# A change to a kernel

A Trainium2 kernel in raw Bass. Each change is traced through the code before it is run; then its result is given, and at the end why.

## The inputs

From the reference program:

~~~python
D_MODEL = 1024
BATCH = 1
SEQ = 1024
DEPTH = 2
N_MIXERS = 2
N_RET_LAYERS = (DEPTH + N_MIXERS - 1) // N_MIXERS
N_NA_LAYERS = DEPTH // N_MIXERS
MIX_WIDTH = D_MODEL
MEM_LEN = 256
MEM_HEADS = 4
MEM_WIDTH = D_MODEL // 4
MEM_HEAD_DIM = MEM_WIDTH // MEM_HEADS
TOK_WIDTH = MIX_WIDTH - MEM_WIDTH
RET_HEADS = 6
RET_HEAD_DIM = TOK_WIDTH // RET_HEADS
RET_CHUNK = 128
RET_ROPE_BASE = 10000.0
GN_EPS = 1e-5
NA_HEADS = 12
NA_HEAD_DIM = TOK_WIDTH // NA_HEADS
GRID_W = 64
NA_WIN_R = 8
NA_WIN_C = 16
NA_QB = 16
NA_KB = 32
FFN_HIDDEN = ((8 * D_MODEL + 3 * 256 - 1) // (3 * 256)) * 256
EPS = 1e-6
kernel_name = "hybrid_retention_natten_memory_encoder"
_drawn_inputs = setup_inputs
def setup_inputs(seed: int = 0) -> dict:
    key = jax.random.key(seed)
    ks = jax.random.split(key, 16)
    f32 = jnp.float32
    x = jax.random.normal(ks[0], (BATCH, SEQ, D_MODEL), f32)
    mem = jax.random.normal(ks[1], (BATCH, MEM_LEN, D_MODEL), f32)
    norm_g = 1.0 + 0.02 * jax.random.normal(ks[2], (DEPTH, 4, D_MODEL), f32)
    mem_norm_g = 1.0 + 0.02 * jax.random.normal(ks[3], (D_MODEL,), f32)
    mem_w_kv = jax.random.normal(ks[4], (D_MODEL, 2 * MEM_WIDTH), f32) * D_MODEL ** -0.5
    ret_w_in = jax.random.normal(ks[5], (N_RET_LAYERS, D_MODEL, 4 * TOK_WIDTH + MEM_WIDTH), f32) * D_MODEL ** -0.5
    ret_w_out = jax.random.normal(ks[6], (N_RET_LAYERS, MIX_WIDTH, D_MODEL), f32) * MIX_WIDTH ** -0.5
    ret_gn_g = 1.0 + 0.02 * jax.random.normal(ks[7], (N_RET_LAYERS, TOK_WIDTH), f32)
    ret_gn_b = 0.02 * jax.random.normal(ks[8], (N_RET_LAYERS, TOK_WIDTH), f32)
    base = jnp.log(-jnp.log(1.0 - 2.0 ** (-5.0 - jnp.arange(RET_HEADS, dtype=f32))))
    ret_decay = base[None, None, :] + 0.05 * jax.random.normal(ks[9], (N_RET_LAYERS, 2, RET_HEADS), f32)
    na_w_in = jax.random.normal(ks[10], (N_NA_LAYERS, D_MODEL, 3 * TOK_WIDTH + MEM_WIDTH), f32) * D_MODEL ** -0.5
    na_w_out = jax.random.normal(ks[11], (N_NA_LAYERS, MIX_WIDTH, D_MODEL), f32) * MIX_WIDTH ** -0.5
    na_rpb = 0.1 * jax.random.normal(ks[12], (N_NA_LAYERS, NA_HEADS, 2 * NA_WIN_R - 1, 2 * NA_WIN_C - 1), f32)
    ffn_w_in = jax.random.normal(ks[13], (DEPTH, D_MODEL, 2 * FFN_HIDDEN), f32) * D_MODEL ** -0.5
    ffn_w_out = jax.random.normal(ks[14], (DEPTH, FFN_HIDDEN, D_MODEL), f32) * FFN_HIDDEN ** -0.5
    return {"x": x, "mem": mem, "norm_g": norm_g, "mem_norm_g": mem_norm_g, "mem_w_kv": mem_w_kv,
            "ret_w_in": ret_w_in, "ret_w_out": ret_w_out, "ret_gn_g": ret_gn_g, "ret_gn_b": ret_gn_b,
            "ret_decay": ret_decay, "na_w_in": na_w_in, "na_w_out": na_w_out, "na_rpb": na_rpb,
            "ffn_w_in": ffn_w_in, "ffn_w_out": ffn_w_out}
def setup_inputs(seed=0):
    import zlib
    import numpy as np
    out = dict(_drawn_inputs(seed))
    spreads = {}
    factors = {'mem_norm_g': 8.0, 'ret_gn_g': 12.435, 'ret_gn_b': 26.221, 'na_rpb': 25.409}
    for name, (base, spread) in spreads.items():
        noise = np.random.default_rng([zlib.crc32(name.encode()), seed]).standard_normal(out[name].shape)
        drawn = base * np.exp(spread * noise) if base else spread * noise
        out[name] = __import__('jax').numpy.asarray(drawn.astype(out[name].dtype))
    for name, factor in factors.items():
        out[name] = (out[name] * factor).astype(out[name].dtype)
    return out
~~~

## The kernel

This version passes the check below. Parts that the changes do not touch are left out, as marked.

~~~python
import numpy as np
from contextlib import ExitStack
import concourse.bass as bass
from concourse import mybir
P = 128
D = 1024
KD = D // P
SEQ = 1024
HALF = SEQ // 2
TT = HALF // P
MEM = 256
RH = 6
HP = 6
ROWS, GW = 16, 64
WR, WC = 8, 16
# ... lines 16 to 19 left out
QC, KC, KR = 32, 40, 9
OFFS = 2 * WR - 2
BIASW = KC + 8
V_ROWS = (0, 3, 6, 2, 5, 8, 4, 7, 10, 9, 12, 11, 14)
RPB_PAD = 64
# ... lines 25 to 34 left out
def unit_rows():
    rows, at = [], 0
    for count, times, phase in ((4, 1, "mem"), (4 * RH + 2, 1, "ret"), (KD, 2, "out"),
                                (3 * HP + 2, 1, "na"), (KD, 2, "out")):
        for _ in range(times):
            rows += list(range(at, at + count))
        at += count
    return rows
# ... lines 43 to 59 left out
def trunk_program(nc, wpack, w1, w2, x, mem, gains, gain_rows, gn, decay, rpb, ropes, decay_consts, na_masks, ident_c, out):
# ... lines 61 to 63 left out
    AX = mybir.AxisListType
# ... lines 65 to 74 left out
    KB = 1024
    base = (nc.sbuf_base + 31) // 32 * 32
    def at(name, shape, dt, off):
        return nc.alloc_sbuf_tensor_at(name, shape, dt, offset=base + off)
# ... lines 79 to 81 left out
    SM = 36 * KB
# ... lines 83 to 92 left out
    negmax = at("negmax", [P, 4, 2], F32, SM + 1920)
# ... lines 94 to 100 left out
    maxraw = at("maxraw", [P, 4, 2], F32, SM + 2400)
# ... lines 102 to 104 left out
    Z = SM + 3 * KB
    Y = at("Y", [P, TT, D], F32, Z)
# ... lines 107 to 113 left out
    X = Z + 38 * KB
    aT = at("aT", [P, 2, 2, KD, HALF], F32R, X)
    catf = at("catf", [P, KD, SEQ], F32, X)
    catT = at("catT", [P, 2, 2, KD, HALF], F32R, X + 32 * KB)
    OPS = at("OPS", [P, SLOTS, 2, HALF], F32R, 12 * KB)
    OPX = at("OPX", [P, 2, 2, HALF], F32R, X + 104 * KB)
    AOP = at("AOP", [P, 7, 2, 4, HALF], F32R, X)
    S3R = at("S3R", [P, 4, HALF], F32, X + 40 * KB)
    RAWA = at("RAWA", [P, 2, 4, HALF], F32, X + 48 * KB)
    RAWB = at("RAWB", [P, 4, HALF], F32, X + 64 * KB)
    S2R = at("S2R", [P, 4, HALF], F32, X + 72 * KB)
    S1R = at("S1R", [P, 4, HALF], F32, X + 88 * KB)
    TW = at("TW", [P, 4, HALF], F32, X + 112 * KB)
    s1 = at("s1", [P, HALF], F32, X + 120 * KB)
    u2 = at("u2", [P, HALF], F32, X + 122 * KB)
    up1 = at("up1", [P, HALF], F32, X + 124 * KB)
    sg0 = at("sg0", [P, HALF], F32, X + 126 * KB)
    sg1 = at("sg1", [P, HALF], F32, X + 128 * KB)
# ... lines 132 to 134 left out
    BW = at("BW", [P, 5, K2, HALF], F32, X)
    Y1 = at("Y1", [P, TT, D], F32, X + 112 * KB)
    Yb = at("Yb", [P, TT, D], F32, X + 96 * KB)
    W = X + 64 * KB
    W += 6 * KB
    bdK = at("bdK", [P, 2, 2 * MEM], F32, W + 53 * KB)
    memV = at("memV", [P, 2, 2 * P], F32, W + 57 * KB)
    MQ = at("MQ", [P, 2, SEQ], F32, Z + 16 * KB)
    SB = at("SB", [P, 3, 512], F32, Z + 24 * KB)
# ... lines 144 to 158 left out
    mvT = at("mvT", [P, 2, MEM], F32, W + 17 * KB)
    qpair = at("qpair", [P, 2, ROWS, 2 * QC], F32, W)
    TRswap = at("TRswap", [P, OFFS, BIASW], F32, W + 8 * KB)
    TB = at("TB", [P, 2, 2, OFFS, KC], F32, W + 16 * KB)
    nmask = at("nmask", [P, 2 * 2 * KC + KR], F32, W + 25 * KB)
    vTn = at("vTn", [P, 2, ROWS * KC], F32, W + 25 * KB + 768)
    TI = at("TI", [P, 2, 2, KR, KC], F32, W + 30 * KB + 768)
    Vc = at("Vc", [P, 2 * len(V_ROWS), P], F32, W + 36 * KB + 512)
    TR = at("TR", [P, OFFS, BIASW], F32, W + 49 * KB + 512)
    with ExitStack() as ctx:
        PS = ctx.enter_context(nc.psum_tensor("PS", [P, 8, 512], F32))
# ... lines 170 to 202 left out
        s_mm, s_add, s_exp, s_nrm, s_tr, pt_ev, pv, o_ev = (
            sem(n) for n in ("s_mm", "s_add", "s_exp", "s_nrm", "s_tr", "pt_ev", "pv", "o_ev"))
        vn_tr, vn_a, vn_d = sem("vn_tr"), sem("vn_a"), sem("vn_d")
        rpb_st, tb_ld, tb_m, tb_rdy, nmask_ld = (
            sem("rpb_st"), sem("tb_ld"), sem("tb_m"), sem("tb_rdy"), sem("nmask_ld"))
        d_own, p_own, a_own = sem("d_own"), sem("p_own"), sem("a_own")
# ... lines 209 to 239 left out
            return Hb[:, xi, :] if xi < 2 else Yb[:, xi - 2, :] if xi < 6 else Y[:, xi - 6, :]
        GAIN = [4, 0, 0, 1, 1, 2, 2, 3, 3]
        U_OUT = [U_OUT0, U_OUT1]
        U_IN = [U_RET, U_NA]
        N_IN = [4 * RH + 2, 3 * HP + 2]
        R_ROW = 32
        R_END = [16, R_ROW + HP * ROWS]
        RUN_A0 = (0, 16, 0, 0)
        RUN_A1 = (16, 16, 0, 8)
        def o_count(r):
            return r if r <= R_ROW else R_ROW + (r - R_ROW) // 4
        DIRECT = (7, 15)
        def stored(c):
            return 16 * len([b for b in range(c % 2, c + 1, 2) if b not in DIRECT])
        def unit_bank(n):
# ... lines 255 to 260 stand in the diff
            first = min(max(2 * j - WR // 2, 0), ROWS - WR)
            return first, WR if edge else KR, 2 * j, t % 2
        def chunks(t):
            first, n, _, w = window(t)
            return [(2 * V_ROWS.index(first + r) + w, KC * min(3, n - r)) for r in range(0, n, 3)]
        PIECES = 3 * KD
        AHEAD, EARLY = 3, 5
        def pieces_at(t, total, steps, early=0):
            left = total - early
            return range(early + left * t // steps, early + left * (t + 1) // steps) if t < steps else range(0)
        def units_done(t, total, steps, early=0):
            return [u for u in range(total // KD) if KD * u + KD - 1 in pieces_at(t, total, steps, early)]
        def steps(run):
            return run[1] + 3
        LAST = ROWS + 4
        def w_slot(n):
# ... lines 277 to 346 left out
        def _(sp):
# ... lines 348 to 412 left out
            def cat_back(l, th, tiles):
                cols = slice(HALF * th, HALF * th + HALF)
                sp.wait_ge(*USED[U_OUT[l] - 1])
                for k in tiles:
                    sp.wait_ge(oc_st[k % 2], stored(8 * l + k))
                    sp.dma_start(catf[:, k, cols], cat_dram[l, k, :, cols]).then_inc(cat_ld[th][k], 16)
# ... lines 419 to 463 left out
            def ffn(l):
                first = len(W1_EARLY)
                for m in range(first - 1, first + 1):
                    load_w1(l, m)
                for j in range(KH):
                    for m in (first + 2 * j + 1, first + 2 * j + 2):
# ... lines 470 to 521 left out
            for first in (0, RPB_PAD + rpb_n):
                sp.dma_start(bass.AP(rpb_dram, first, [[8, 8], [1, 8]]),
# ... lines 524 to 527 left out
            sp.dma_start(memkv_dram[:, 0:1024], bdK[:, :, :].rearrange("p a c -> p (a c)")).then_inc(mkv_st, 16)
# ... lines 529 to 548 left out
            def load_bias(hp):
                if hp:
                    sp.wait_ge(tb_rdy, hp)
                for g in range(2):
                    for p in range(2):
                        first = RPB_PAD + (2 * hp + g) * 465 + 31 * (1 - p) - 24
                        src = bass.AP(rpb_dram, first, [[1, QC], [31, OFFS], [1, BIASW]])
                        for half, dst in ((g, TR), (1 - g, TRswap)):
                            at_p = 2 * QC * half + QC * p
# ... lines 558 to 562 left out
            sp.dma_start(bdK[:, :, :].rearrange("p a c -> p (a c)"), memkv_dram[:, 0:1024]).then_inc(mkv_ld, 16)
# ... lines 564 to 588 left out
        def _(pool):
            done = [0]
            own = [0]
            def link(ins):
                own[0] += 1
                ins.then_inc(p_own, 1)
                pool.wait_ge(p_own, own[0])
# ... lines 596 to 603 left out
            def inv_rms(col, ready, need, signal):
                pool.wait_ge(ready, need)
                link(pool.tensor_scalar(msq[:, col:col + 1], sumsq[:, col:col + 1], 1.0, 1e-6, ALU.mult, ALU.add))
# ... lines 607 to 610 left out
            def post_factor(s, th, i):
# ... lines 612 to 617 left out
                link(pool.tensor_tensor(msq[:, N_T + e:N_T + e + 1], sumsq[:, N_T + e:N_T + e + 1],
                                        halfsq[:, col:col + 1], ALU.add))
                pool.tensor_tensor(rstd[:, N_T + e:N_T + e + 1], msq[:, N_T + e:N_T + e + 1], minus_half[:, 0:1], ALU.pow)\
                    .then_inc(post_rs, 1)
            def first_halves(s, th):
                col = half_sum(s, th, 0)
                pool.wait_ge(y_half, halves(s, th, TT - 1))
                link(pool.tensor_scalar(halfsq[:, col:col + TT], halfsq[:, col:col + TT], 1e-6, None, ALU.add))
# ... lines 626 to 639 left out
            def combine(l, j, p):
# ... lines 641 to 648 left out
                lo, hi = slice(0, HALF), slice(HALF, 2 * HALF)
# ... lines 650 to 721 left out
            pool.memset(bdK[:, :, :], 0.0).then_inc(zer, 1)
# ... lines 723 to 736 left out
            for h in range(RH + 1):
# ... lines 738 to 741 left out
                if h:
# ... lines 743 to 745 left out
                    for d in range(2):
                        ins = pool.tensor_tensor(qfb[:, d, :].rearrange("p (a c) -> p a c", a=8),
                                                 qT[:, (h - 1) % 2, :].rearrange("p (a c) -> p a c", a=8),
                                                 QD[:, d, h - 1:h, :].to_broadcast([P, 8, P]), ALU.mult)
# ... lines 750 to 752 left out
                    link(pool.tensor_scalar(gvar[:, :], mv[:, :, 1], 1.0, 1e-5, ALU.mult, ALU.add))
# ... lines 754 to 760 left out
            def mask_bias(hp):
                pool.wait_ge(tb_ld, 128 * (hp + 1))
                if hp >= 2:
                    pool.wait_ge(s_add, R_ROW + ROWS * (hp - 1))
                for w in range(2):
                    t = TB[:, hp % 2, w, :, :]
                    mul, add = (nmask[:, (2 * w + i) * KC:(2 * w + i + 1) * KC].rearrange("p (a c) -> p a c", a=1)
                                .to_broadcast([P, OFFS, KC]) for i in range(2))
                    link(pool.tensor_tensor(t, (TR, TRswap)[w][:, :, 8 - 8 * w:8 - 8 * w + KC], mul, ALU.mult))
                    link(pool.tensor_tensor(t, t, add, ALU.add))
                    rows = nmask[:, 4 * KC:4 * KC + KR].rearrange("p (a c) -> p a c", c=1).to_broadcast([P, KR, KC])
                    ins = pool.tensor_tensor(TI[:, hp % 2, w, :, :], t[:, 2:2 + KR, :], rows, ALU.add)
                    if w == 0:
                        link(ins)
                ins.then_inc(tb_rdy, 1)
# ... lines 776 to 785 left out
        def _(act):
# ... lines 787 to 799 left out
            def square(src, total, ready, need, signal):
# ... lines 801 to 805 left out
                act.activation(junk[n % 2][:, 0:src.shape[1]], src, ACT.Square, scale=1.0 / 32, accum_out=total).then_inc(signal, 1)
# ... lines 807 to 810 left out
            def turn(t, part=range(KD)):
                width = MEM if t == 0 else HALF
# ... lines 813 to 817 left out
                for k in part:
# ... lines 819 to 824 left out
                    bank = turn_bank(t, k)
                    dst = aT[:, th, 0, k, 0:width]
                    if t in (3, 7):
                        act.activation(RAWA[:, k // 4, k % 4, :], PS[:, bank, :], ACT.Copy, scale=gT[:, GAIN[t], k:k + 1])
                        dst = AOP[:, k // 4, 0, k % 4, :]
                    act.activation(dst, PS[:, bank, 0:width], ACT.Copy,
                                   scale=gT[:, GAIN[t], k:k + 1]).then_inc(a_hi, 1)
            def post_square(s, th, half, i):
                bank = PS[:, (D0[s // 2] if half else 4 - D0[s // 2]) + i, :]
                need = 16 * (s // 2) + 8 * th + 4 * half + i + 1
                if half:
                    square(bank, total(N_T + 8 * s + 4 * th + i), y_done, need, y_sq)
                else:
                    col = half_sum(s, th, i)
                    square(bank, halfsq[:, col:col + 1], y_done, need, y_half)
# ... lines 840 to 1002 left out
                        pre_square(s, 0, q - 62)
                    if 68 <= q < 72:
                        col = half_sum(s, 1, q - 68)
                        square(Y1[:, q - 68, HALF:D], halfsq[:, col:col + 1], g_ed, 24 * l + 17 + q - 68, y_half)
                    if 72 <= q < 76 and l == 0:
                        turn(5, (2 * q - 144, 2 * q - 143))
                if l == 0:
                    his(U_NA + 1)
                for i in range(TT):
                    square(Y1[:, i, 0:HALF], total(N_T + 8 * s + TT + i), g_ed, 24 * l + 21 + i, y_sq)
                if l == 0:
                    his(U_NA + 2)
                post_out(s, 1)
            def probs(r, is_mem):
                act.wait_ge(s_add, r + 1)
# ... lines 1018 to 1026 stand in the diff
                else:
                    keys = KC * window((r - R_ROW) % ROWS)[1]
                    act.activation(SB[:, r % 3, 0:keys], SB[:, r % 3, 0:keys], ACT.Exp, bias=negmax[:, r % 4, 0:1], scale=-1.0,
                                   accum_out=rowsum[:, r % 4, 0:1]).then_inc(s_exp, 1)
            def take_pt(r):
                act.wait_ge(s_tr, r + 1)
                if r >= 3:
                    act.wait_ge(pv, r - 2)
                if r < R_ROW:
                    parts = [(P, 0, 512)]
                elif window((r - R_ROW) % ROWS)[1] == KR:
                    parts = [(3 * KC, 0, 3 * P)]
                else:
                    parts = [(3 * KC, 0, 2 * P), (2 * KC, 2 * P, 3 * P)]
                for keys, c0, c1 in parts:
                    ins = act.activation(PT[0:keys, r % 3, c0:c1], PS[0:keys, banks(r)[1], c0:c1], ACT.Copy)
# ... lines 1043 to 1048 left out
            def mem_step(run, t):
                r0, tiles = run[:2]
                if t < tiles:
                    probs(r0 + t, True)
                if 0 <= t - 2 < tiles:
                    take_pt(r0 + t - 2)
# ... lines 1055 to 1077 left out
            act.activation(mvT[:, 0, :], PS[:, 0, 0:MEM], ACT.Copy).then_inc(ev_act, 1)
            act.wait_ge(w_used, 4)
            act.activation(mvT[:, 1, :], PS[:, 2, 0:MEM], ACT.Copy).then_inc(ev_act, 1)
# ... lines 1081 to 1086 left out
            take(U_RET, MQ[:, 0, :])
            his(U_RET + 4)
            take(U_RET + 1, MQ[:, 1, :])
# ... lines 1090 to 1122 left out
            for h in range(1, RH + 1):
# ... lines 1124 to 1155 left out
                for b in range(2):
                    ins = act.activation(PS[:, b, :], PS[:, b, :], ACT.Identity,
                                         scale=gnT[:, 0, g:g + 1], bias=gnT[:, 1, g:g + 1])
# ... lines 1159 to 1166 left out
            take(U_NA, MQ[:, 0, :])
            his(U_NA + 4)
            take(U_NA + 1, MQ[:, 1, :])
# ... lines 1170 to 1181 left out
            def take_query_value(hp, i):
# ... lines 1183 to 1186 left out
                if i == 2:
                    act.wait_ge(*USED[n])
                    for th in range(2):
                        for w in range(2):
                            first = (GW - KC) * w
                            ins = act.activation(
                                vTn[:, w, th * ROWS // 2 * KC:(th + 1) * ROWS // 2 * KC].rearrange("p (a c) -> p a c", c=KC),
                                PS[:, 2 * (n % 2) + th, :].rearrange("p (a c) -> p a c", c=GW)[:, :, first:first + KC],
# ... lines 1195 to 1200 left out
            for hp in range(1, HP + 1):
                for i, c in enumerate((0, 16)):
                    act.wait_ge(vn_tr, 4 * hp - 3 + 2 * i)
                    for b in range(2):
                        ins = act.activation(Vc[0:3 * KC, c + 4 * b:c + 4 * b + 4, :].rearrange("p a c -> p (a c)"),
                                             PS[0:3 * KC, 4 + b, :], ACT.Copy)
                    ins.then_inc(vn_a, 1)
                r0 = R_ROW + ROWS * (hp - 1)
# ... lines 1209 to 1211 left out
                for t in range(LAST):
                    if t < ROWS:
                        probs(r0 + t, False)
                    if 0 <= t - 2 < ROWS:
                        take_pt(r0 + t - 2)
# ... lines 1217 to 1226 left out
        def _(dve):
            own = [0]
            place = [None]
            def link(ins):
                own[0] += 1
                ins.then_inc(d_own, 1)
                dve.wait_ge(d_own, own[0])
            def pre(xi, src, dst):
                dve.wait_ge(pre_rs, xi + 1)
                dve.tensor_scalar(dst, src, rstd[:, xi:xi + 1], None, ALU.mult).then_inc(xs, 1)
            def turn(t, part=range(KD)):
                width = MEM if t == 0 else HALF
                th = 1 if t in (2, 6) else 0
                for k in part:
                    bank = turn_bank(t, k)
# ... lines 1242 to 1245 left out
                    dve.scalar_tensor_tensor(out=lo, in0=PS[:, bank, 0:width],
                                             scalar=gT[:, GAIN[t], k:k + 1],
                                             in1=hi.bitcast(F32),
                                             op0=ALU.mult, op1=ALU.subtract).then_inc(a_lo, 1)
            def post_in_tile(s, th, i):
                Yt = y_tiles(s, th)
                dve.wait_ge(y_sq, 8 * s + 4 * th + i + 1)
                dve.tensor_tensor(Yt[:, i, :], Yt[:, i, :], gB[:, :], ALU.mult).then_inc(y_cp, 1)
            def post_half(s, th, half, i):
                cols = slice(HALF * half, HALF * half + HALF)
                if half:
# ... lines 1257 to 1259 left out
                bank = PS[:, (D0[s // 2] if half else 4 - D0[s // 2]) + i, :]
                dve.tensor_tensor(y_tiles(s, th)[:, i, cols], bank, gB[:, cols], ALU.mult).then_inc(y_cp if half else y_late, 1)
            def post_in_late(s, i, half):
                cols = slice(HALF * half, HALF * half + HALF)
                if half:
# ... lines 1265 to 1267 left out
                dve.tensor_tensor(Y1[:, i, cols], Y1[:, i, cols], gB[:, cols], ALU.mult).then_inc(y_late if half else y_cp, 1)
            def post_add(s, th, i):
# ... lines 1270 to 1274 left out
                dve.scalar_tensor_tensor(out=Hb[:, i, :], in0=Yt[:, i, :], scalar=rstd[:, N_T + e:N_T + e + 1],
                                         in1=Hb[:, i, :], op0=ALU.mult, op1=ALU.add).then_inc(h_new, 1)
# ... lines 1277 to 1307 left out
            def turn_second(l):
# ... lines 1309 to 1312 left out
                for k in range(4):
                    dve.wait_ge(r_a, 4 * l + k + 1)
                    ins = dve.scalar_tensor_tensor(out=S1R[:, k, :], in0=PS[:, late_bank(l, k), :], scalar=gT[:, gain, 4 + k:5 + k],
                                                   in1=RAWB[:, k, :], op0=ALU.mult, op1=ALU.add)
# ... lines 1317 to 1327 left out
            def lo_second(l):
                gain = GAIN[4 * l + 4]
                dve.wait_ge(o_used, N_IN_FF * l + 4)
                for k in range(4):
                    ins = dve.scalar_tensor_tensor(out=AOP[:, 6, 1, k, :], in0=PS[:, late_bank(l, k), :],
                                                   scalar=gT[:, gain, 4 + k:5 + k], in1=AOP[:, 6, 0, k, :].bitcast(F32),
                                                   op0=ALU.mult, op1=ALU.subtract)
                ins.then_inc(r_lo, 1)
            def hidden_sum(l, j, p):
# ... lines 1337 to 1344 left out
                dve.tensor_tensor(dst, PS[:, in_bank(l, j, p), :], with_, ALU.add).then_inc(f_ed, 1)
            def hidden_part(l, j, part):
                g, pair = KH * l + j, K2 * l + j // 2
                if part == 0:
# ... lines 1349 to 1352 left out
                    dve.tensor_tensor(HT[:, 2 + j % 2, :], sg0_of(j), up0[:, :], ALU.mult).then_inc(f_h, 1)
                    dve.wait_ge(f_ea, gated(l, j, 2))
                    dve.tensor_tensor(HT[:, j % 2, :], sg1[:, :], up1[:, :], ALU.mult).then_inc(f_h, 1)
                elif part == 1:
# ... lines 1357 to 1360 left out
                    dve.tensor_tensor(HT[:, 4, :], HT[:, 2, :], HT[:, 3, :], ALU.add).then_inc(f_s, 1)
# ... lines 1362 to 1394 left out
            def out_sum(l, turn, part, tiles=range(TT)):
                lo, hi = slice(0, HALF), slice(HALF, D)
                for i in tiles:
                    x, y = PS[:, D0[l] + i, :], PS[:, 4 - D0[l] + i, :]
                    dst, bank, with_ = ((Y1[:, i, hi], x, Y1[:, i, lo]), (Y[:, i, hi], y, Y1[:, i, hi]),
# ... lines 1400 to 1411 left out
                    dve.tensor_tensor(dst, bank, with_, ALU.add).then_inc(g_ed, 1)
# ... lines 1413 to 1418 left out
            def ffn(l):
# ... lines 1420 to 1451 left out
                        out_sum(l, q // K2 - 1, (2, 3, 4)[q // K2 - 4])
                    if q == 59:
                        dve.wait_ge(g_ld, 16 * (s + 1))
                    if 59 <= q < 63:
                        post_in_tile(s, 0, q - 59)
                    if 61 <= q < 65:
                        post_add(s, 0, q - 61)
                    if 64 <= q < 68 and l == 0:
                        post_scale(s, 0, q - 64)
                    if 72 <= q < 76 and l == 0:
                        turn(5, (2 * q - 144, 2 * q - 143))
                    if 69 <= q < 73:
                        post_in_late(s, q - 69, 1)
                for i in range(TT + 1):
                    if i < TT:
                        out_sum(l, 6, 5, (i,))
# ... lines 1468 to 1492 stand in the diff
                link(dve.reciprocal(rowinv[:, r % 4, 0:n], rowsum[:, r % 4, 0:n]))
                w = MEM if is_mem else KC * window((r - R_ROW) % ROWS)[1]
                for g in range(n):
                    part = SB[:, r % 3, w * g:w * g + w]
                    ins = dve.tensor_scalar(part, part, rowinv[:, r % 4, g:g + 1], None, ALU.mult)
                ins.then_inc(s_nrm, 1)
            def output_place(c):
                if c in DIRECT:
                    dve.wait_ge(*USED[U_OUT[c // 8] - 1])
                    return catf[:, c % 8, :]
                if c >= 2:
                    dve.wait_ge(oc_st[c % 2], stored(c - 2))
                return OC[:, c % 2, :]
            def mem_step(run, t):
                r0, tiles, _, c0 = run
                q = t - 4
                if 0 <= q < tiles:
                    r, i = r0 + q, q % 8
                    if i == 0:
                        place[0] = output_place(c0 + q // 8)
                    if i % 2:
                        dve.wait_ge(pv, r + 1)
                        dve.tensor_copy(place[0][:, (i - 1) * P:(i + 1) * P], PS[:, banks(r)[2], 0:2 * P]).then_inc(o_ev, 2)
# ... lines 1516 to 1523 stand in the diff
                for piece in pieces:
                    th, k = piece // KD, piece % KD
                    dve.wait_ge(cat_hi, 16 * l + piece + 1)
                    dve.tensor_tensor(catT[:, th, 1, k, :], catf[:, k, HALF * th:HALF * th + HALF],
                                      catT[:, th, 0, k, :].bitcast(F32), ALU.subtract).then_inc(cat_lo, 1)
            def rotate(n, dst, parts=range(4)):
                dve.wait_ge(*USED[n])
                for part in parts:
                    th = part // 2
                    cols = slice(HALF * th, HALF * th + HALF)
                    src = PS[:, unit_bank(n) + th, :]
                    if part % 2 == 0:
                        dve.tensor_tensor(dst[:, cols], src, ropeC[:, cols], ALU.mult)
                        link(dve.tensor_tensor(rtmp[0:64, :], src[64:128, :], ropeS[64:128, cols], ALU.mult))
                    else:
                        link(dve.tensor_tensor(rtmp[64:128, :], src[0:64, :], ropeS[0:64, cols], ALU.mult))
                        ins = dve.tensor_tensor(dst[:, cols], dst[:, cols], rtmp[:, :], ALU.add)
                        if th == 0:
                            link(ins)
# ... lines 1543 to 1549 left out
            def memory_keys(n):
                dve.wait_ge(*USED[n])
                for g in range(2):
                    ins = dve.tensor_copy(bdK[64 * g:64 * g + 64, n, MEM * g:MEM * g + MEM],
                                          PS[64 * g:64 * g + 64, 2 * n, 0:MEM])
# ... lines 1555 to 1570 left out
            def decays(t):
                if t == 2:
                    dve.wait_ge(dec_e, 1)
                    link(dve.tensor_scalar(lg[:, :, :].rearrange("p a c -> p (a c)"), lgb[:, :], -1.0, None, ALU.mult))
                    dve.wait_ge(zer, 2)
                    dve.wait_ge(rpb_st, 48)
                    for d in range(2):
                        ins = dve.tensor_scalar(kprod[:, d, :], lg[:, d, :], colc[:, d:d + 1], None, ALU.mult)
                    ins.then_inc(dec_rdy, 1)
                if t == 3:
                    dve.wait_ge(dec_e, 2)
                    link(dve.tensor_scalar(kdec[:, :, :], kdec[:, :, :], float(P) ** -0.5, None, ALU.mult))
                if 4 <= t < 4 + RH:
                    h = t - 4
                    dve.wait_ge(dec_e, 4 + h)
                    dve.tensor_tensor(dexp[:, 0, :], dexp[:, 0, :], dconst[:, 2, :], ALU.mult)
                    link(dve.tensor_tensor(dexp[:, 1, :], dexp[:, 1, :], dconst[:, 3, :], ALU.mult))
                    dve.tensor_tensor(DM[:, h, :], dexp[:, 0, :], dexp[:, 1, :], ALU.add).then_inc(dec_rdy, 1)
# ... lines 1589 to 1593 left out
            def values(h):
# ... lines 1595 to 1599 left out
                for b in range(2):
                    ins = dve.tensor_tensor(ST[:, 4 * b:4 * b + 4, :], PS[:, b, :].rearrange("p (a c) -> p a c", a=4),
                                            DM[:, h - 1:h, :].to_broadcast([P, 4, P]), ALU.mult)
                ins.then_inc(st_rdy, 1)
            def scan(h, beside=None):
                g = h - 1
                dve.wait_ge(kv_mm, h)
                def kv(c, d):
                    bank = (2, 3, 0, 1)[c // 2]
                    return PS[:, bank, 256 * (c % 2) + P * d:256 * (c % 2) + P * d + P]
                for c in range(7):
                    dve.scalar_tensor_tensor(out=states[:, c + 1, 0, :], in0=states[:, c, 0, :],
                                             scalar=cdec[:, 0, g:g + 1], in1=kv(c, 0), op0=ALU.mult, op1=ALU.add)
                    b = 7 - c
                    ins = dve.scalar_tensor_tensor(out=states[:, b - 1, 1, :], in0=states[:, b, 1, :],
                                                   scalar=cdec[:, 1, g:g + 1], in1=kv(b, 1),
                                                   op0=ALU.mult, op1=ALU.add)
                    if c < 6:
                        link(ins)
# ... lines 1619 to 1621 left out
            def group_norm(h, beside=None):
# ... lines 1623 to 1625 left out
                link(ins)
# ... lines 1627 to 1632 left out
                for c in range(8):
                    ins = dve.tensor_scalar(ST[:, c, :], PS[:, 2 + c // 4, (c % 4) * P:(c % 4 + 1) * P],
                                            mv[:, c, 0:1], grstd[:, c:c + 1], ALU.subtract, ALU.mult)
                ins.then_inc(yn_rdy, 1)
            def gated_values(h):
# ... lines 1638 to 1642 left out
                for b in range(2):
                    cols = slice(HALF * b, HALF * b + HALF)
                    ins = dve.tensor_tensor(dst[:, cols], OC[:, c % 2, cols], PS[:, b, :], ALU.mult)
# ... lines 1646 to 1689 left out
            for hp in range(1, HP + 1):
                dve.wait_ge(vn_tr, 4 * hp - 2)
                for b in range(2):
                    ins = dve.tensor_copy(Vc[0:3 * KC, 8 + 4 * b:8 + 4 * b + 4, :].rearrange("p a c -> p (a c)"),
                                          PS[0:3 * KC, 6 + b, :])
                ins.then_inc(vn_d, 1)
                dve.wait_ge(vn_tr, 4 * hp)
                dve.tensor_copy(Vc[0:2 * KC, 24:26, :].rearrange("p a c -> p (a c)"), PS[0:2 * KC, 6, 0:2 * P]).then_inc(vn_d, 1)
                g = hp - 1
                r0 = R_ROW + ROWS * g
                if hp == HP:
                    cat_split(1, range(1))
                for t in range(LAST):
                    q = t - 4
                    if 0 <= q < ROWS and q % 4 == 3:
                        if q == 3:
                            place[0] = output_place(9 + hp)
                        dve.wait_ge(pv, r0 + q + 1)
                        for w in range(2):
                            ins = dve.tensor_copy(
                                place[0][:, (q - 3) * GW:(q + 1) * GW]
                                .rearrange("q (j p w c) -> q w j p c", p=2, w=2, c=QC)[:, w, :, :, :],
                                PS[:, 7, 0:4 * GW].rearrange("q (j w p c) -> q w j p c", w=2, p=2, c=QC)[:, w, :, :, ::-1])
                        ins.then_inc(o_ev, 1)
                        if q == ROWS - 1:
# ... lines 1715 to 1721 stand in the diff
                        take_k(U_NAH + 3 * hp + 1)
                    if hp == HP and t in (2, 5, 8, 11, 14):
                        cat_split(1, [(t + 1) // 3])
            out_phase(1)
            ffn(1)
        @block.tensor
        def _(pe):
            def three(dst, stat, mov, start, stop, onto=False):
                pe.matmul(dst, stat[0], mov[0], start=start, stop=False, skip_group_check=onto)
                pe.matmul(dst, stat[0], mov[1], start=False, stop=False, skip_group_check=onto)
                return pe.matmul(dst, stat[1], mov[0], start=False, stop=stop, skip_group_check=onto)
            def wtile(n, k):
                c = slice(k * P, (k + 1) * P)
                return whi[:, w_slot(n), c], wlo[:, w_slot(n), c]
            def turn(t, free, part=range(KD)):
                if N_TURNS[t] == 4:
# ... lines 1738 to 1800 left out
            def out_rows(l, st, k, tiles=range(TT), free=None):
# ... lines 1802 to 1805 left out
                for i in tiles:
# ... lines 1807 to 1809 left out
                    rows, f = slice(i * P, (i + 1) * P), slice(HALF * (k % 2), HALF * (k % 2) + HALF)
                    ins = three(PS[:, (D0[l] if fh else 4 - D0[l]) + i, :], (catT[:, th, 0, k, rows], catT[:, th, 1, k, rows]),
# ... lines 1812 to 1814 left out
                if k % 2 and tiles[-1] == TT - 1 and USED[n][0] is w_used:
                    ins.then_inc(w_used, 1)
            def out_unit(l, st, u, tiles=range(TT), free=None):
                out_rows(l, st, 2 * u, tiles, free)
                out_rows(l, st, 2 * u + 1, tiles)
# ... lines 1820 to 1822 left out
            def turn_second(l, part, tiles=range(TT)):
                t = 4 * l + 4
                if part == 0 and tiles[0] == 0:
                    pe.wait_ge(y_cp, 16 * l + 2 * TT)
                for i in tiles if part == 0 else ():
# ... lines 1828 to 1839 left out
            def in_product(l, q):
# ... lines 1841 to 1865 left out
                for k in range(4):
                    if j == 0 and p in "12":
                        pe.wait_ge(a_lo, a_before(4 * l + 3) + KD)
                    c = slice(k * P, (k + 1) * P)
# ... lines 1870 to 1873 left out
            def out_product(l, q, tiles=range(TT)):
# ... lines 1875 to 1878 left out
                for i in tiles:
# ... lines 1880 to 1887 left out
                    c = slice(i * P, (i + 1) * P)
# ... lines 1889 to 1893 left out
                if tiles[-1] == TT - 1:
# ... lines 1895 to 1912 left out
            def out_project(l):
                def second(i):
                    if l == 0:
                        return [(oc_rdy, 8)] if i < 2 else [(yn_rdy, RH)]
                    return [[(s_exp, R_END[1])], [(s_exp, R_END[1])], [(pt_ev, R_END[1])], [(oc_rdy, 16)]][i]
                def third(i):
                    return [(y_late, halves(2 * l, 0, i))]
                def fourth(i):
                    return [(y_cp, 16 * l + i + 1)]
                t = 4 * l + 3
                for k in range(6, KD):
                    out_rows(l, 0, k, range(2 if l == 0 and k == 6 else 0, TT))
                for st, free in ((1, second), (2, third)):
                    for u in range(4):
                        out_unit(l, st, u, free=free)
                def turned_free(k):
                    return [(y_late, halves(2 * l, 1, TT - 1))] if k < 4 else [(a_lo, a_before(t) + k - 3)]
                out_unit(l, 3, 0, free=fourth)
                turn(t, turned_free, range(4))
                out_unit(l, 3, 1)
                turn(t, turned_free, range(4, 8))
# ... lines 1934 to 1948 stand in the diff
                    pe.wait_ge(pt_ev, r)
                width, sizes = P, [P] * 4
                if r >= R_ROW:
                    width, sizes = 3 * KC, [keys for _, keys in chunks((r - R_ROW) % ROWS)]
                for c, keys in enumerate(sizes):
                    ins = pe.transpose(PS[0:keys, banks(r)[1], c * P:(c + 1) * P],
                                       SB[:, r % 3, c * width:c * width + keys], ident[:, :])
                ins.then_inc(s_tr, 1)
# ... lines 1957 to 1965 stand in the diff
                    turn_probs(r0 + t - 2)
                for n, k in fill[2:]:
                    project(n, k)
                last = t - 3
                for q in (last - 1, last) if 0 <= last < tiles and last % 2 else ():
                    r = r0 + q
                    hp = hp0 + q // 8
                    pe.wait_ge(pt_ev, r + 1)
                    if r and r % 2 == 0:
                        pe.wait_ge(o_ev, o_count(r))
                    for kc in range(2):
                        for g in range(2):
                            ins = pe.matmul(PS[64 * g:64 * g + 64, banks(r)[2], (r % 2) * P:(r % 2 + 1) * P],
                                            memV[:, kc, P * hp + 64 * g:P * hp + 64 * g + 64],
                                            PT[:, r % 3, (2 * g + kc) * P:(2 * g + kc + 1) * P],
                                            start=(kc == 0), stop=(kc == 1))
# ... lines 1982 to 1984 left out
            for n in range(4):
# ... lines 1986 to 1988 left out
                for k in range(KD):
                    if n == 0:
                        pe.wait_ge(a_lo, k + 1)
                    ins = three(PS[:, 2 * (n % 2), 0:MEM], wtile(n, k), (aT[:, 0, 0, k, 0:MEM], aT[:, 0, 1, k, 0:MEM]),
# ... lines 1993 to 2011 left out
            def chunk_scores(h):
# ... lines 2013 to 2031 left out
                for c in range(8):
                    cc = slice(c * P, (c + 1) * P)
# ... lines 2034 to 2036 left out
            def chunk_states(h):
                pe.wait_ge(vfb_rdy, h)
                pe.wait_ge(v_rdy, h)
                for c in range(8):
                    if c == 4:
                        pe.wait_ge(st_rdy, h)
                    bank = (2, 3, 0, 1)[c // 2]
                    ins = pe.matmul(PS[:, bank, 256 * (c % 2):256 * (c % 2) + 256], Ktok[:, c, :],
                                    vfb[:, c, :, :].rearrange("p a c -> p (a c)"), start=True, stop=True)
                ins.then_inc(kv_mm, 1)
            def chunk_outputs(h):
                pe.wait_ge(scan_rdy, h)
                pe.wait_ge(qfb_rdy, h)
                for c in range(8):
                    dst = PS[:, 2 + c // 4, (c % 4) * P:(c % 4 + 1) * P]
                    cc = slice(c * P, (c + 1) * P)
# ... lines 2053 to 2061 left out
            for h in range(1, RH):
                n = U_RETH + 4 * h
                if h == 1:
                    pe.wait_ge(s_exp, 16)
# ... lines 2066 to 2099 left out
            for hp in range(1, HP + 1):
                n = U_NAH + 3 * hp
                g = hp - 1
                r0 = R_ROW + ROWS * g
# ... lines 2104 to 2110 left out
                pe.wait_ge(s_exp, r0)
                pe.wait_ge(s_add, r0)
                def turn_values(c, bank):
                    row, keys = V_ROWS[c // 2], KC * min(3, ROWS - V_ROWS[c // 2])
                    return pe.transpose(PS[0:keys, bank, (c % 4) * P:(c % 4 + 1) * P],
                                        vTn[:, c % 2, row * KC:row * KC + keys], ident[:, :])
# ... lines 2117 to 2119 left out
                pe.wait_ge(pt_ev, r0)
                pe.wait_ge(o_ev, o_count(r0))
# ... lines 2122 to 2136 left out
                def pair_scores(t):
                    pe.wait_ge(s_add, r0 + t)
                    for w in range(2):
                        r = r0 + t + w
                        first, rows, _, _ = window(t + w)
                        for b in range(2):
                            half, to = slice(GW * b, GW * b + GW), GW * (b ^ w)
                            keys = kTn[half, g % 2, first * GW:(first + rows) * GW].rearrange("p (a c) -> p a c", c=GW)
                            dst = PS[to:to + GW, banks(r)[0], 0:rows * KC].rearrange("p (a c) -> p a c", a=rows)
                            ins = pe.matmul(dst, qpair[half, g % 2, t + w, :],
                                            keys[:, :, (GW - KC) * w:(GW - KC) * w + KC], start=True, stop=True)
                        ins.then_inc(s_mm, 1)
                def pair_values(t):
                    for w in range(2):
                        r = r0 + t + w
# ... lines 2152 to 2155 left out
                        for c, (place, keys) in enumerate(parts):
                            for b in range(2):
                                half, col = slice(GW * b, GW * b + GW), c * P + GW * (b ^ w)
                                ins = pe.matmul(PS[half, 7, ((t + w) % 4) * GW:((t + w) % 4 + 1) * GW], Vc[0:keys, place, half],
# ... lines 2160 to 2169 left out
                for t in range(0, LAST, 2):
                    if 0 <= t - 3 < ROWS:
                        turn_probs(r0 + t - 3)
# ... lines 2173 to 2177 left out
                    if 0 <= t - 2 < ROWS:
                        if t == 2:
                            pe.wait_ge(vn_d, 2 * hp)
                        turn_probs(r0 + t - 2)
# ... lines 2182 to 2184 left out
def constants():
    half = P // 2
    inv = (np.float32(10000.0) ** (-np.arange(half, dtype=np.float32) / np.float32(half))).astype(np.float32)
# ... lines 2188 to 2193 left out
    rows = [np.maximum(rel, 0), np.maximum(-rel, 0), (rel >= 0) * scale, (rel <= 0) * scale,
            np.broadcast_to(i[None, :] + 1, (P, P)), np.broadcast_to(P - i[None, :], (P, P)),
            np.stack([P - 1 - i, i] + [0 * i] * 6, axis=1)]
    decay_consts = np.concatenate(rows, axis=1).astype(np.float32)
    masks = np.zeros((2, 2, QC, 2 * 2 * KC + KR), dtype=np.float32)
    for w in range(2):
        q = QC * w + np.arange(QC)[::-1, None]
        k = (GW - KC) * w + np.arange(KC)[None, :]
        start = np.clip(q - WC // 2, 0, GW - WC)
        inside = (k >= start) & (k < start + WC)
        masks[:, :, :, 2 * w * KC:(2 * w + 1) * KC] = inside
        masks[:, :, :, (2 * w + 1) * KC:(2 * w + 2) * KC] = np.where(inside, 0, -1e30)
    masks[:, 0, :, 4 * KC + KR - 1] = -1e30
    masks[:, 1, :, 4 * KC] = -1e30
    return ropes, decay_consts, masks.reshape(P, -1), np.eye(P, dtype=np.float32)
def kernel(x, mem, norm_g, mem_norm_g, mem_w_kv, ret_w_in, ret_w_out, ret_gn_g, ret_gn_b, ret_decay,
# ... lines 2210 to 2213 left out
    def tiles(w, *groups):
# ... lines 2215 to 2217 left out
    def rows(w, order):
        return w.reshape(KD, P, 2, HALF)[order].reshape(4, 2, P, 2, HALF).transpose(3, 0, 2, 1, 4).reshape(KD, P, UW)
    tok = RH * P
    ret, na = a["ret_w_in"][0], a["na_w_in"][0]
    wpack = np.concatenate([
        tiles(a["mem_w_kv"], 4),
        tiles(ret[:, 4 * tok:], 2), tiles(ret[:, :4 * tok], 4, RH), rows(a["ret_w_out"][0], [6, 7, 0, 1, 2, 3, 4, 5]),
        tiles(na[:, 3 * tok:], 2), tiles(na[:, :3 * tok], 3, HP), rows(a["na_w_out"][0], [6, 7, 0, 1, 2, 3, 4, 5])])
    w1 = np.stack([tiles(a["ffn_w_in"][l], 2, KH) for l in range(2)])
# ... lines 2227 to 2240 left out
    args = [nc.dram_tensor(k, v.shape, mybir.dt.from_np(v.dtype), kind="ExternalInput").ap() for k, v in arrays.items()]
# ... lines 2242 to 2245 left out
~~~

## The check

Each version is built for the chip and then run in the instruction-level simulator with its race detector on. The run must end, and the outputs must be finite and agree with the reference within bounds. A version can fail by a data race, a semaphore race, a deadlock, NaN or inf, wrong values, a read of memory that it has not written, or a refusal by the build. The simulator fills memory that was never written with NaN and refuses most reads of bytes that still belong to an earlier tile.

## Change 1, to the kernel above

~~~diff
--- before.py
+++ after.py
@@ -255,6 +255,8 @@
             return 2 * (n % 2) + (4 if U_RETH + 4 <= n < U_OUT0 else 0)
         def banks(r):
             return 4 + r % 2, 6, 7
+        def memory_scores(r):
+            return PS[:, 4:6, MEM * (r % 2):MEM * (r % 2) + MEM]
         def window(t):
             j = t // 2
             edge = j < WR // 4 or j >= (ROWS - WR // 2) // 2
@@ -1018,9 +1020,8 @@
                 if is_mem:
                     if r >= 3:
                         act.wait_ge(s_tr, r - 2)
-                    bank = banks(r)[0]
                     for g in range(2):
-                        ins = act.activation(SB[:, r % 3, MEM * g:MEM * g + MEM], PS[:, bank, MEM * g:MEM * g + MEM],
+                        ins = act.activation(SB[:, r % 3, MEM * g:MEM * g + MEM], memory_scores(r)[:, g, :],
                                              ACT.Exp, bias=negmax[:, r % 4, g:g + 1], scale=0.125,
                                              accum_out=rowsum[:, r % 4, g:g + 1])
                     ins.then_inc(s_exp, 1)
@@ -1468,25 +1469,28 @@
                     if i:
                         post_in_late(s, i - 1, 0)
                 post_out(s, 1)
-            def peak(r, is_mem, t=0, hp=0):
+            def memory_peaks(r):
+                dve.wait_ge(s_mm, r + 2)
+                if r >= 4:
+                    dve.wait_ge(s_exp, r - 2)
+                two = slice(r % 4, r % 4 + 2)
+                link(dve.tensor_reduce(maxraw[:, two, :], PS[:, 4:6, :].rearrange("p g (w c) -> p w g c", w=2),
+                                       AX.X, ALU.max))
+                dve.tensor_scalar(negmax[:, two, :], maxraw[:, two, :], -0.125, None, ALU.mult).then_inc(s_add, 2)
+            def peak(r, t, hp):
                 dve.wait_ge(s_mm, r + 1)
                 if r >= 4:
                     dve.wait_ge(s_exp, r - 3)
                 bank = banks(r)[0]
-                if is_mem:
-                    link(dve.tensor_reduce(maxraw[:, r % 4, :], PS[:, bank, :].rearrange("p (g c) -> p g c", g=2),
-                                           AX.X, ALU.max))
-                    dve.tensor_scalar(negmax[:, r % 4, :], maxraw[:, r % 4, :], -0.125, None, ALU.mult).then_inc(s_add, 1)
-                else:
-                    if t == 0:
-                        dve.wait_ge(tb_rdy, hp + 1)
-                    if r >= 3:
-                        dve.wait_ge(s_tr, r - 2)
-                    first, n, row, w = window(t)
-                    dr = first - row + WR - 2
-                    bias = (TI[:, hp % 2, w, :, :] if n == KR else TB[:, hp % 2, w, dr:dr + WR, :]).rearrange("p a c -> p (a c)")
-                    dve.tensor_tensor_reduce(SB[:, r % 3, 0:n * KC], PS[:, bank, 0:n * KC], bias, -1.0, 3.0e38,
-                                             ALU.add, ALU.min, negmax[:, r % 4, 0:1]).then_inc(s_add, 1)
+                if t == 0:
+                    dve.wait_ge(tb_rdy, hp + 1)
+                if r >= 3:
+                    dve.wait_ge(s_tr, r - 2)
+                first, n, row, w = window(t)
+                dr = first - row + WR - 2
+                bias = (TI[:, hp % 2, w, :, :] if n == KR else TB[:, hp % 2, w, dr:dr + WR, :]).rearrange("p a c -> p (a c)")
+                dve.tensor_tensor_reduce(SB[:, r % 3, 0:n * KC], PS[:, bank, 0:n * KC], bias, -1.0, 3.0e38,
+                                         ALU.add, ALU.min, negmax[:, r % 4, 0:1]).then_inc(s_add, 1)
             def normalise(r, is_mem):
                 dve.wait_ge(s_exp, r + 1)
                 n = 2 if is_mem else 1
@@ -1516,8 +1520,8 @@
                     if i == 7:
                         dve.wait_ge(o_ev, o_count(r + 1))
                         dve.engine_nop().then_inc(oc_rdy, 1)
-                if t < tiles:
-                    peak(r0 + t, True)
+                if t < tiles and t % 2 == 0:
+                    memory_peaks(r0 + t)
                 if 0 <= t - 1 < tiles:
                     normalise(r0 + t - 1, True)
             def cat_split(l, pieces):
@@ -1715,7 +1719,7 @@
                             dve.wait_ge(o_ev, o_count(r0 + ROWS))
                             dve.engine_nop().then_inc(oc_rdy, 1)
                     if t < ROWS:
-                        peak(r0 + t, False, t, g)
+                        peak(r0 + t, t, g)
                     if 0 <= t - 1 < ROWS:
                         normalise(r0 + t - 1, False)
                     if hp < HP and 1 in units_done(t, PIECES, ROWS, EARLY):
@@ -1934,15 +1938,17 @@
                 for i in range(TT):
                     out_unit(l, 3, 2, (i,))
                     out_unit(l, 3, 3, (i,))
-            def scores(r, stat, mov):
-                if r >= 2:
-                    pe.wait_ge(s_add, r - 1)
-                    pe.wait_ge(s_exp, r - 1)
-                dst = PS[:, banks(r)[0], :]
-                if len(mov.shape) == 3:
-                    rows, cols = mov.shape[1:]
-                    dst = PS[:, banks(r)[0], 0:rows * cols].rearrange("p (a c) -> p a c", a=rows)
-                pe.matmul(dst, stat, mov, start=True, stop=True).then_inc(s_mm, 1)
+            def head_scores(r, tok, hp):
+                if r:
+                    pe.wait_ge(s_add, r)
+                    pe.wait_ge(s_exp, r)
+                for w in range(2):
+                    cols = slice((tok + w) * P, (tok + w + 1) * P)
+                    for g in range(2):
+                        half = slice(64 * g, 64 * g + 64)
+                        ins = pe.matmul(memory_scores(r + w)[:, g, :], MQ[half, hp, cols],
+                                        bdK[half, hp, MEM * g:MEM * g + MEM], start=True, stop=True)
+                    ins.then_inc(s_mm, 1)
             def turn_probs(r):
                 pe.wait_ge(s_nrm, r + 1)
                 if r:
@@ -1957,9 +1963,8 @@
             def mem_step(run, t, fill=()):
                 r0, tiles, hp0 = run[:3]
                 fill = list(fill)
-                if t < tiles:
-                    hp, i = hp0 + t // 8, t % 8
-                    scores(r0 + t, MQ[:, hp, i * P:(i + 1) * P], bdK[:, hp, :])
+                if t < tiles and t % 2 == 0:
+                    head_scores(r0 + t, t % 8, hp0 + t // 8)
                 for n, k in fill[:2]:
                     project(n, k)
                 if 0 <= t - 2 < tiles:
~~~

### Trace

1. Hunks in order.
   - `memory_scores(r)` is new: PSUM banks 4 and 5, columns 256·(r%2) to +256, one bank per head g.
   - ACT `probs` reads `memory_scores(r)[:, g, :]` instead of half g of bank 4+r%2.
   - DVE `memory_peaks(r)` is new: one reduce for two tiles, `maxraw` and `negmax` slots r%4 and r%4+1, `s_add` +2. `peak` loses its memory branch and changes signature.
   - DVE `mem_step` calls `memory_peaks` at even t.
   - The neighbourhood loop calls `peak(r0 + t, t, g)`.
   - PE `scores` becomes `head_scores`: four matmuls with 64 contraction rows, `s_mm` +1 per tile.
   - PE `mem_step` calls it at even t.

2. Values. `memory_keys` writes `bdK[64 * g:64 * g + 64, n, MEM * g:MEM * g + MEM]`. The new moving operand is `bdK[half, hp, MEM * g:MEM * g + MEM]` with the same half, so it reads only key bytes. The old 128-row product added zeros from the other block. The stationary operand is `MQ[half, hp, cols]`, [64, 128], and the moving one is [64, 256]. The output is [128, 256] fp32, 1 KiB inside one 2 KiB bank. At t=0 the tokens are 0 and 1 of hp 0; at t=6, tiles 6 and 7; at t=8, hp 1 with tiles 0 and 1; at t=14, hp 1 with 6 and 7. No pair crosses a head pair. Values agree with the old product.

3. Do two row tiles meet in one bank? g=0 uses rows 0-63 and always writes bank 4; g=1 uses rows 64-127 and always writes bank 5. The order is bank 4, 5, 4, 5. The Trainium skill's PSUM page makes two TensorE writes from different row tiles of one tiling mode into one bank × quadrant at the same time a collision. Fixing each head to its bank avoids this in both w trips. Both operands of each matmul start at partition 0 or both at 64, and the output starts at 0, so positions are legal.

4. Does the w=1 matmul with `start=True` spoil tile w=0 in the same bank? It clears written-bits over the bank, but not data, and every group here is one matmul with start and stop. Nothing accumulates later onto the first half. `chunk_states` also puts two such products of 256 columns in one bank, which DVE then reads.

5. `s_mm` sits on the g=1 matmul only. The skill's TensorE page states that matmuls start and complete in program order, so g=0 of that tile has landed at the increment. After pair r, `s_mm` is r+2.

6. DVE reading. `memory_peaks(r)` waits `s_mm` ≥ r+2: 2 at r=0, 4 at r=2, 16 at r=14, 32 at r=30. The view of `PS[:, 4:6, :]` has free dimensions w (step 256, 2), g (step 512, 2), c (step 1, 256), all inside each partition. Reducing X gives [P, 2, 2], matching `maxraw[:, two, :]`, in w, g order. ACT later takes `negmax[:, r % 4, g:g + 1]`, the same order. An engine read across two PSUM banks in one instruction is allowed on trn2. There is one PSUM input, and the outputs are in SBUF.

7. Slots. r%4 is 0 or 2 as both runs start even (0 and 16), so the slice is 0:2 or 2:4 and never leaves the 4 slots. Overwriting slots of tiles r-4 and r-3 needs their exponentials finished. `dve.wait_ge(s_exp, r - 2)` covers tiles 0 to r-3, exactly those: 2 at r=4. `maxraw` goes through `link` before the scaling reads it. Its previous reader, the scaling for r-4, raised `s_add`, on which PE waited before the matmuls behind the present `s_mm`.

8. Bank reuse. Two tiles now fill both banks, so double buffering is gone. `head_scores(2)` waits `s_add` ≥ 2 and `s_exp` ≥ 2: both peaks and both exponentials of pair 0 are complete before bank 4 is rewritten. At r=14 it is 14 and 14. Could ACT and DVE read a bank together? ACT on tile r waits `s_add` ≥ r+1, first met by the +2 after the pair's reduce. The next reduce waits for an `s_mm` issued only after `s_exp` reached that pair's start. These three engines are serialized over both banks.

9. Starts and ends. `head_scores(0)` has no wait and touches bank 5 one step earlier than before. Early projections of memory and head 0 use banks 0 to 3 by `unit_bank` and `PS[:, 2 * (n % 2), 0:MEM]`. `turn_bank` and the lines before run A0 are left out, but MQ is taken from projections that consume every turned tile. The exact start wait for MQ is not printed. At r=16 the waits are now 16 and 16, stricter than 15. After A0, `pe.wait_ge(s_exp, 16)` stands before head 1's units in banks 4 to 7. After A1, PE waits `s_exp` and `s_add` ≥ r0 = 32. Both exits cover both banks.

10. Deadlock through the stronger waits? Queues by hand:
    - t=0: PE scores 0, 1 → `s_mm` 2; DVE → `s_add` 2; ACT exp 0.
    - t=1: ACT exp 1 needs `s_add` ≥ 2, present; DVE normalises 0.
    - t=2: PE needs `s_exp` 2, present, → `s_mm` 4, then `turn_probs(0)` with `s_nrm` 1. DVE peaks 2, 3, then normalises 1. ACT exp 2, `take_pt(0)`.
    - t=3: ACT exp 3 needs `s_tr` ≥ 1, met at PE step 2.
    - t=4: PE needs `s_exp` 4, from ACT step 3. PE then turns 2 (`s_nrm` 3 from DVE step 3) and forms values 0 and 1 on `pt_ev` 2 from ACT step 3.
    - t=14: PE needs `s_exp` 14, from ACT step 13; that exponential needs `s_tr` ≥ 11, turned at PE step 12. `take_pt(10)` before it needs `pv` ≥ 8, reached at PE step 10.

    PE at step t depends only on ACT step t-1 and DVE step t-2. Unit evacuations at steps up to t-1 depend on projections PE issued earlier. No cycle shows.

11. Could different increments meet one wait? `s_add` is raised by DVE alone, `s_mm` by PE alone, `s_exp` by ACT alone, and totals stay 16, 32 and r+1 afterwards. +2 on a compute instruction already appears as `then_inc(o_ev, 2)`.

12. Neighbourhood part. `peak(r0 + t, t, g)` gives the old values of t and hp, and its waits and reduction are unchanged. At r=32, `s_exp` ≥ 29 releases `negmax` slot 0 of tile 28. The ACT else branch never used the removed `bank`. No printed line calls the removed `scores`; `pair_scores` issues its own matmuls.

13. Weighing: no printed line yields a fault. The riskiest access is the rewriting of banks 4 and 5 while ACT may still read the previous pair, closed by `pe.wait_ge(s_exp, r)`, with the row-tile hazard closed by `memory_scores(r + w)[:, g, :]`. Residual doubt is the four-dimensional two-bank reduce and the hidden run entries. The forecast is a pass.

Verdict before the run: it passes the check (chance of passing: 88 in 100).

### Result

The version passed the check. It also gave the right result on a Trainium2 chip.

## Why change 1 passed

A near version failed with a data race:

~~~text
PsumBankConflict: PSUM bank conflict (core 0): DVE READ(PS) and the earlier PE WRITE(PS) both use PSUM bank 4, partitions 0-31, and nothing orders them: the earlier instruction is PE instruction #279 and engine DVE is only synchronized with PE instructions through #278.
Prior Instruction I-12585 :  PE Matmult out=[dt.float32@PS_set+2304:[[4096, 128], [1, 256]]] in=[dt.float32@bdK_106_set:[[1024, 64], [1, 256]], dt.float32@MQ_108_set+128:[[2048, 64], [1, 128]]] start_tensor_calc=True stop_tensor_calc=True tile_size=(64, 128) tile_position=(0, 0) 
[cut]
~~~

From that version to this one (the hunks that bear on the fault; one other is left out):

~~~diff
--- before.py
+++ after.py
@@ -1470,22 +1470,26 @@
                         post_in_late(s, i - 1, 0)
                 post_out(s, 1)
-            def peak(r, is_mem, t=0, hp=0):
+            def memory_peaks(r):
+                dve.wait_ge(s_mm, r + 2)
+                if r >= 4:
+                    dve.wait_ge(s_exp, r - 2)
+                two = slice(r % 4, r % 4 + 2)
+                link(dve.tensor_reduce(maxraw[:, two, :], PS[:, 4:6, :].rearrange("p g (w c) -> p w g c", w=2),
+                                       AX.X, ALU.max))
+                dve.tensor_scalar(negmax[:, two, :], maxraw[:, two, :], -0.125, None, ALU.mult).then_inc(s_add, 2)
+            def peak(r, t, hp):
                 dve.wait_ge(s_mm, r + 1)
                 if r >= 4:
                     dve.wait_ge(s_exp, r - 3)
                 bank = banks(r)[0]
-                if is_mem:
-                    link(dve.tensor_reduce(maxraw[:, r % 4, :], memory_scores(r), AX.X, ALU.max))
-                    dve.tensor_scalar(negmax[:, r % 4, :], maxraw[:, r % 4, :], -0.125, None, ALU.mult).then_inc(s_add, 1)
-                else:
-                    if t == 0:
-                        dve.wait_ge(tb_rdy, hp + 1)
-                    if r >= 3:
-                        dve.wait_ge(s_tr, r - 2)
-                    first, n, row, w = window(t)
-                    dr = first - row + WR - 2
-                    bias = (TI[:, hp % 2, w, :, :] if n == KR else TB[:, hp % 2, w, dr:dr + WR, :]).rearrange("p a c -> p (a c)")
-                    dve.tensor_tensor_reduce(SB[:, r % 3, 0:n * KC], PS[:, bank, 0:n * KC], bias, -1.0, 3.0e38,
-                                             ALU.add, ALU.min, negmax[:, r % 4, 0:1]).then_inc(s_add, 1)
+                if t == 0:
+                    dve.wait_ge(tb_rdy, hp + 1)
+                if r >= 3:
+                    dve.wait_ge(s_tr, r - 2)
+                first, n, row, w = window(t)
+                dr = first - row + WR - 2
+                bias = (TI[:, hp % 2, w, :, :] if n == KR else TB[:, hp % 2, w, dr:dr + WR, :]).rearrange("p a c -> p (a c)")
+                dve.tensor_tensor_reduce(SB[:, r % 3, 0:n * KC], PS[:, bank, 0:n * KC], bias, -1.0, 3.0e38,
+                                         ALU.add, ALU.min, negmax[:, r % 4, 0:1]).then_inc(s_add, 1)
             def normalise(r, is_mem):
                 dve.wait_ge(s_exp, r + 1)
@@ -1517,6 +1521,6 @@
                         dve.wait_ge(o_ev, o_count(r + 1))
                         dve.engine_nop().then_inc(oc_rdy, 1)
-                if t < tiles:
-                    peak(r0 + t, True)
+                if t < tiles and t % 2 == 0:
+                    memory_peaks(r0 + t)
                 if 0 <= t - 1 < tiles:
                     normalise(r0 + t - 1, True)
~~~

Each head now has its own bank: `memory_scores(r)` puts tiles r and r+1 in the two column halves of banks 4 and 5. The Trainium skill's PSUM page states the deciding rule: two engines on one bank × quadrant collide, even at disjoint columns.

The easiest break is DVE reading tile r while PE still writes tile r+1. `dve.wait_ge(s_mm, r + 2)` in `memory_peaks` closes it, because the second tile raises `s_mm` only after its own `g=1` matmul.

The near version took one peak per tile through `peak`, which waits `s_mm` ≥ r+1. The message shows the consequence. PE #279 writes `PS_set+2304` = 4·512 + 256, so bank 4 in the odd tile's half, from partitions 0 to 63 of `bdK` and `MQ`. DVE is ordered only through #278, likely the even tile's `g=1` matmul, which carries the increment. The DVE instruction's id is not in the printed part; its read is likely the even tile's reduce.

In the other direction, `pe.wait_ge(s_add, r)` and `pe.wait_ge(s_exp, r)` in `head_scores` hold the next pair until both reads of the last pair are done. The former layout gave tile r+1 the other bank, so r+1 sufficed there.

The trace in hindsight. The forecast was right. Steps 5, 6 and 8 decide it: the increment on each tile's last matmul, the wait for r+2, and the serialization of the three engines. The trace never asked what a wait of r+1 would leave open, and its closing step named `pe.wait_ge(s_exp, r)` as the key line, while the near run points to the `s_mm` count.

Step 10 is false in "PE at step t depends only on ACT step t-1 and DVE step t-2": `turn_probs(2)` at t=4 needs `s_nrm` 3 from DVE step 3, so DVE step t-1. No cycle follows.

Step 9 rested on left-out lines for the entry to the first run. The pass settles that no race was found there and that the two-bank reduce is accepted. The chip run gave the right result too.

To carry over. When a relayout puts two tiles' matmul outputs into the same PSUM bank × quadrant, check that each reader's wait counts the last matmul into it, not just the one that wrote the columns it reads, or that the later matmul waits for the reader.
